# A change to a kernel

A Trainium2 kernel in raw Bass. Each change is traced through the code before it is run; then its result is given, and at the end why.

## The inputs

From the reference program:

~~~python
D_MODEL = 1024
BATCH = 1
SEQ = 256
DEPTH = 2
GRID_W = 64
CTX_LEN = 256
N_EVEN = (DEPTH + 1) // 2
N_ODD = DEPTH // 2
MIX_WIDTH = D_MODEL
DA_HEADS = 4
DA_DK = 64
DA_DV = 2 * DA_DK
MLA_HEADS = 4
MLA_NOPE = 128
MLA_ROPE = 64
MLA_V = 128
MLA_Q_LORA = 256
MLA_KV_LORA = 128
EV_IN = 3 * DA_HEADS * 2 * DA_DK + MLA_Q_LORA + MLA_KV_LORA + MLA_ROPE
NA_HEADS = 16
NA_DH = 64
NA_KH = 8
NA_KW = 16
D_FF = -(-8 * D_MODEL // (3 * 256)) * 256
ROPE_THETA = 10000.0
Q_BLOCK = 128
EPS = 1e-6
NEG_INF = -1e30
CHUNK = 64
PE_DIM = 256
M_HEADS = 4
M_DK = 256
M_DV = 256
M_QK = M_HEADS * M_DK
M_V = M_HEADS * M_DV
CONV_K = 4
R_HEADS = 4
R_DK = 256
R_DV = 512
R_QK = R_HEADS * R_DK
R_V = R_HEADS * R_DV
ROPE_BASE = 10000.0
D_FF_2 = 4 * D_MODEL
IN_SIZES = (M_QK, M_QK, M_V, M_V, M_HEADS, M_HEADS, R_QK, R_QK, R_V, R_V, D_MODEL, D_MODEL)
N_IN = M_QK * 2 + M_V * 2 + M_HEADS * 2 + R_QK * 2 + R_V * 2 + D_MODEL * 2
F_GATE_OFFSET = M_QK * 2 + M_V * 2 + M_HEADS
def setup_inputs(seed=0):
    out = dict(first_inputs(seed))
    for name, value in second_inputs(seed + 1).items():
        if name != "x":
            out[name + "_2"] = value
    return out
def setup_inputs(seed=0):
    import zlib
    import numpy as np
    out = dict(_drawn_inputs(seed))
    spreads = {}
    factors = {'da_q_g': 5.784,
     'da_k_g': 5.042,
     'da_lq1': 200.0,
     'da_lk1': 3.212,
     'da_lq2': 3.305,
     'mla_q_a_g': 8.0,
     'mla_kv_a_g': 5.48,
     'mla_q_g': 8.0,
     'mla_k_g': 8.0,
     'mla_kr_g': 8.0,
     'na_q_g': 8.0,
     'na_k_g': 8.0,
     'na_rpb': 5.832,
     'conv_b_2': 8.0,
     'm_norm_g_2': 3.234,
     'r_norm_g_2': 3.182,
     'b_ff2_2': 3.392,
     'norm3_g_2': 21.02,
     'b_ff1_2': 3.148}
    for name, (base, spread) in spreads.items():
        noise = np.random.default_rng([zlib.crc32(name.encode()), seed]).standard_normal(out[name].shape)
        drawn = base * np.exp(spread * noise) if base else spread * noise
        out[name] = __import__('jax').numpy.asarray(drawn.astype(out[name].dtype))
    for name, factor in factors.items():
        out[name] = (out[name] * factor).astype(out[name].dtype)
    return out
~~~

## The kernel

This version passes the check below. Parts that the changes do not touch are left out, as marked.

~~~python
import itertools
from contextlib import ExitStack
import numpy as np
import concourse.bass as bass
from concourse import mybir
ALU = mybir.AluOpType
ACT = mybir.ActivationFunctionType
F32 = mybir.dt.float32
F32R = mybir.dt.float32r
AX_X = mybir.AxisListType.X
P = 128
D = 1024
KD = D // P
SEQ = 256
TX = SEQ // P
GRID_W = 64
DA_H, DA_DK, DA_DV = 4, 64, 128
ML_H, ML_NOPE, ML_ROPE, ML_V = 4, 128, 64, 128
ML_QL, ML_KVL = 256, 128
ML_QK = ML_NOPE + ML_ROPE
NA_H, NA_DH, NA_KH, NA_KW = 16, 64, 8, 16
# ... lines 22 to 29 left out
NC_ = 512
KC = 4
CHUNK = KC * NC_
# ... lines 33 to 38 left out
MOD_SEQ = [(l, j) for l in range(2) for part in MOD_PARTS[l] for j in part]
# ... lines 40 to 42 left out
RING = 4
HI_RING = 3
# ... lines 45 to 53 left out
    at, out = 0, {}
# ... lines 55 to 66 left out
    half = DA_DK // 2
# ... lines 68 to 86 left out
class Event:
    def __init__(self, sem, name, plan):
        self.sem, self.name, self.plan, self.count = sem, name, plan, 0
    def now(self, *step, by=1):
        self.count += by
        self.plan[(self.name, step)] = self.count
        return self.sem, by
    def after(self, *step):
        return self.sem, self.plan.get((self.name, step), 1)
# ... lines 96 to 102 stand in the diff
    phases = {}
    da, mla, na = [], [], []
    for h in range(DA_H):
        for t in range(4):
            k0, nk = (0, 512) if t < TX else (256, 256)
            da.append(dict(scores=[[(v["dqT"][64 * i:64 * i + 64, h, t * P:(t + 1) * P],
                                     v["dkT"][64 * i:64 * i + 64, h, k0:k0 + nk])] for i in range(2)],
                           nk=nk, dv=DA_DV,
                           value=[v["zv"][:, (k0 // P) + j, h * 128:(h + 1) * 128] for j in range(nk // P)],
# ... lines 112 to 132 left out
def build_program(nc, plan, ins, out):
    x_d, ctx_d, chunks_d, cols_d, rows_d, tabs_d, modb_d, rel_d, brows_d, bgate_d, wgate_d, nrows_d, pT_d = ins
    ctx = ExitStack()
    with ctx:
# ... lines 137 to 154 left out
        wlo_, _ = place("w_lo", RING * CHUNK, F32R, raw_at)
        whi_, _ = place("w_hi", HI_RING * CHUNK, F32R)
        xhi_, xhi_at = place("x_hi", 4096, F32R)
        xlo_, xlo_at = place("x_lo", 4096, F32R)
        free_a, _ = place("free_a", 4096, F32, xhi_at)
        free_b, _ = place("free_b", 4096, F32, xlo_at)
        X_ = place("X", 4 * D)[0]
        X = X_[:, :].rearrange("p (w k t) -> p w k t", w=2, k=KD)
        xn_, xn_at = place("xn", 4 * D)
        xnr_, _ = place("xn_r", 4 * D, F32R, xn_at)
        G, g_at = place("G", 4096)
        G_r, _ = place("G_r", 4096, F32R, g_at)
        SCR, scr_at = place("SCR", 2048)
        SCR_r, _ = place("SCR_r", 2048, F32R, scr_at)
# ... lines 169 to 175 left out
        pT = place("pT", 512)[0]
# ... lines 177 to 180 left out
        stat = place("stat", 216)[0]
        small = place("small", 64)[0]
# ... lines 183 to 185 left out
        BIGR, _ = place("BIGR", n_big, F32R, big_at)
# ... lines 187 to 189 left out
        PS = ctx.enter_context(nc.psum_tensor("PS", [P, 8, 512], F32))
        def col(name):
            return colt[:, cs[name][0]:cs[name][1]]
        def row(name):
            return rowt[:, rs[name][0]:rs[name][1]]
        def tab(name, parts=P):
            return tabt[0:parts, ts[name][0]:ts[name][1]]
        ident = tab("ident")
        def pair_of(t, n, k):
            return tuple(a[:, 0:k * n].rearrange("p (k t) -> p k t", k=k) for a in t)
        hT = {4: pair_of((xhi_, xlo_), 512, KD), 2: pair_of((xhi_, xlo_), 256, KD)}
# ... lines 201 to 206 left out
        xn = xn_[:, :].rearrange("p (t d) -> p t d", t=4)
        big = lambda a, n: BIG[:, a:a + n]
        bigr = lambda a, n: BIGR[:, a:a + n]
        zq, zk, zv = (big(2048 * i, 2048).rearrange("p (t c) -> p t c", t=4) for i in range(3))
        zc = big(6144, 4 * EV_C).rearrange("p (t c) -> p t c", t=4)
        ev_out = [zc, zq, zk, zv]
        q_l0 = big(8448, 3072).rearrange("p (t c) -> p t c", t=4)
        k_l0, mv_l0 = (G[:, 2048 * i:2048 * i + 2048].rearrange("p (t h d) -> p t h d", t=4, h=4) for i in range(2))
        v = {"zv": zv, "y4": xn, "mv": mv_l0}
        v["dqT"] = free_b[:, 0:2048].rearrange("p (h t) -> p h t", h=4)
        v["dkT"] = free_b[:, 2048:4096].rearrange("p (h t) -> p h t", h=4)
        v["qnT"] = big(0, 2048).rearrange("p (h t) -> p h t", h=4)
        v["knT"] = big(2048, 2048).rearrange("p (h t) -> p h t", h=4)
        v["qrT"] = big(6144, 1024).rearrange("p (h t) -> p h t", h=2)
        v["krT"] = big(7936, 512)
# ... lines 222 to 232 stand in the diff
        v["nv"] = big(6144, 4096).rearrange("p (t c) -> p t c", t=4)
        v["nqT"] = pair_of((bigr(10240, 2048), SCR_r), 256, 8)
# ... lines 235 to 239 left out
        units = attention_units(v)
# ... lines 241 to 245 left out
        mv = free_a[:, 2048:4096].rearrange("p (t c) -> p t c", t=2)
# ... lines 247 to 269 left out
        stored = ev("stored")
        stored_s = ev("stored_s")
        squared = ev("squared")
        acted = ev("acted")
        turned = ev("turned")
        copied_v, copied_s = ev("copied_v"), ev("copied_s")
        x_ready, sums_ready, root_ready, normed = ev("x_ready"), ev("sums_ready"), ev("root_ready"), ev("normed")
# ... lines 277 to 283 left out
        pre_turn = ev("pre_turn")
        scored, max_ready, exp_ready, probs_ready = ev("scored"), ev("max_ready"), ev("exp_ready"), ev("probs_ready")
        probs_turned, probsT_ready, attended, y_out = ev("probs_turned"), ev("probsT_ready"), ev("attended"), ev("y_out")
        y_ready = ev("y_ready")
# ... lines 288 to 296 left out
        def copy_plan():
            plan_ = {}
            def add(key, nb, tiles, dst, width=P, kind="plain"):
# ... lines 300 to 307 stand in the diff
            add("qr", 2, 4, lambda b: v["qrT"][:, b, :])
            add("kn", 4, 4, lambda b: v["knT"][:, b, :])
            add("y0", 8, 4, parts(hT[4]), kind="parts")
            add("naq", 8, 2, parts(v["nqT"]), kind="parts")
            add("nak", 8, 4, parts(v["nkT"]), kind="parts")
            for l in range(2):
                add(("ym", l), 8, 2, parts(ymT), kind="parts")
                add(("yr", l), 16, 2, parts(yrT), kind="parts")
                add(("mg", l), 8, 2, parts(hT_b), kind="parts")
            return plan_
        copies = copy_plan()
# ... lines 319 to 327 stand in the diff
            return col(key[0])[:, key[1] * 8 + k:key[1] * 8 + k + 1]
        def hT_of(key):
# ... lines 330 to 338 left out
        def _(pe):
# ... lines 340 to 370 left out
            def tokens(pair):
                return lambda kt, t: tuple(a[:, kt, t * P:(t + 1) * P] for a in pair)
# ... lines 373 to 447 left out
            def updated(st, l):
                return lambda j, i: x_ready.after(st, l, j, i)
# ... lines 450 to 474 left out
                def between(kg):
                    if left and left.pop(0):
                        sum_of_squares(key, 2, True)
# ... lines 478 to 480 left out
                def between(kg):
                    hook = hooks.get(next(count))
                    if hook:
                        hook()
                return between
            def turn(key, nb, tiles, src, ready=None, b0=0):
                kind = copies[key][4]
                for b in range(b0, b0 + nb):
                    bank = turn_bank(key, b)
                    claim(bank)
                    for t in range(tiles):
                        if ready and b == b0:
                            pe.wait_ge(*ready(t))
                        mm = pe.transpose(PS[:, bank, t * P:(t + 1) * P], src(b, t), ident)
# ... lines 495 to 500 stand in the diff
                for b in range(nb):
                    bank = turn_bank(key, b)
# ... lines 503 to 509 left out
            def await_copies(key, nb):
                pe.wait_ge(*copied_v.after(key, (nb - 1) // 2 * 2))
                if nb > 1:
# ... lines 513 to 523 stand in the diff
                    for i, mats in enumerate(d["scores"]):
                        for m, (a, b) in enumerate(mats):
                            mm = pe.matmul(PS[:, s + i, 0:d["nk"]], a, b, start=m == 0, stop=m == len(mats) - 1)
# ... lines 527 to 562 stand in the diff
                def scores(u):
                    s = pair_banks(u)[0]
                    claim(s, s + 1)
                    for x, y in ((0, 0), (0, 1), (1, 0)):
                        for i, (a, b) in enumerate(us[u]["scores"]):
                            mm = pe.matmul(PS[:, s + i, :], a[x], b[y], start=x == y, stop=x == 1, skip_group_check=True)
                    mm.then_inc(*scored.now("na", u))
                    reader[s] = reader[s + 1] = exp_ready.after("na", u)
                def turn_probs(u, i):
                    b = pair_banks(u)[1][i]
                    pe.wait_ge(*probs_ready.after("na", u, i))
                    claim(b)
                    for j in range(4):
                        keys = slice(j * P, (j + 1) * P)
                        mm = pe.transpose(PS[:, b, keys], probs["na"][:, u % 2, i, keys], ident)
                    mm.then_inc(*probs_turned.now("na", u, i))
                    reader[b] = probsT_ready.after("na", u, i)
# ... lines 580 to 639 left out
            def mod_end(l, part):
                mod_turn()
                reader[4] = mod_stored.after(l, part)
# ... lines 643 to 646 left out
            def lora(st, first, k_tiles, width):
                c, w = take_chunk(st, 0, 1)
                for t in range(4):
# ... lines 650 to 656 left out
                    ends(mm, c, st, 0, t)
# ... lines 658 to 697 stand in the diff
                tiles_of = ("ffn", l)
                first_u = 1 if l else 2
                n0 = 0
                for part, n in enumerate(FF_PARTS[l]):
                    project_feat("ffn_in", l, n, hT[tiles], n0=n0, tiles_of=tiles_of, between=between, width=width,
                                 freed=lambda j, i: (unit_acted if i < first_u else stored).after("ffn_in", l, j, i))
# ... lines 704 to 716 left out
            for _ in range(4):
# ... lines 718 to 725 stand in the diff
            swiglu(0, 4)
            root_of_squares(("mix", 1), 4)
            project_tok("od_q", 1, 2, KD, tokens(hT[4]), 1, tiles_of=("mix", 1))
            project_tok("od_kv", 1, 4, KD, tokens(hT[4]), 2)
            pe.wait_ge(*pre_turn.after("na"))
# ... lines 731 to 931 left out
        def _(act):
            def link(ins, e=act_chain, *key):
                ins.then_inc(*e.now(*key))
                act.wait_ge(e.sem, e.count)
# ... lines 936 to 938 left out
            def split_to(last):
                while state["split"] < min(last + 1, len(chunks)):
                    i = state["split"]
                    n = chunks[i]
                    state["split"] += 1
                    act.wait_ge(*w_in[n % RING].after(n))
                    if i >= HI_RING:
                        act.wait_ge(*projected.after("used", chunks[i - HI_RING]))
                    act.activation(w_hi[:, i % HI_RING, :], ring[:, n % RING, :], ACT.Copy).then_inc(*hi_ready.now(n))
# ... lines 948 to 953 left out
            def copy_turned(key, b0=0, nb=None):
# ... lines 955 to 962 stand in the diff
                        act.wait_ge(*turned.after(key, b))
                        act.activation(dst(b)[0], src, ACT.Copy).then_inc(*copied_s.now(key, b))
            def square(key, tiles, k):
                acc, _, sq = sums[tiles]
# ... lines 967 to 969 left out
                act.activation(dst.rearrange("p (w t) -> p w t", t=256), X[:, 0:tiles // 2, k, :],
                               ACT.Square).then_inc(*x_squared.now(key, k))
# ... lines 972 to 1014 left out
            def root(key, n, d):
# ... lines 1016 to 1046 stand in the diff
                def exps(u):
                    s = pair_banks(u)[0]
                    for i in range(2):
                        act.wait_ge(*max_ready.after("na", u, i))
                        if u >= 2:
                            act.wait_ge(*probs_turned.after("na", u - 2, i))
                        k = 2 * (u % 4) + i
                        act.activation(probs["na"][:, u % 2, i, :], PS[:, s + i, :], ACT.Exp,
                                       bias=stat[:, 192 + k:193 + k],
                                       accum_out=stat[:, 200 + k:201 + k]).then_inc(*exp_ready.now("na", u, i))
                    exp_ready.alias("na", u)
                def copy_probs(u):
                    for i, b in enumerate(pair_banks(u)[1]):
                        act.wait_ge(*probs_turned.after("na", u, i))
                        act.activation(probT[:, u % 2, i, :], PS[:, b, :], ACT.Copy).then_inc(*probsT_ready.now("na", u, i))
# ... lines 1062 to 1067 left out
            def modulation(n):
                act.wait_ge(*projected.after("mod", n))
                if n >= 4:
                    act.wait_ge(*mod_turned.after(n - 4))
                act.activation(mod_rows_of(n), PS[:, 5 + n % MOD_BANKS, :], ACT.Copy).then_inc(*mod_rows.now(n))
# ... lines 1073 to 1108 left out
            root("ckv", 4, 128)
            split_to(first_ev + 3)
# ... lines 1111 to 1158 stand in the diff
                square(("ffn", 0), 4, k)
                if k == 3:
# ... lines 1161 to 1314 left out
        def _(dve):
            def link(ins, e=vec_chain, *key):
                ins.then_inc(*e.now(*key))
                dve.wait_ge(e.sem, e.count)
# ... lines 1319 to 1321 left out
            def lo_to(last):
                while made[0] < min(last + 1, len(chunks)):
                    i = made[0]
                    made[0] += 1
                    c = chunks[i]
                    dve.wait_ge(*hi_ready.after(c))
                    dve.tensor_tensor(w_lo[:, c % RING, :], ring[:, c % RING, :], w_hi[:, i % HI_RING, :].bitcast(F32),
                                      ALU.subtract).then_inc(*lo_ready.now(c))
# ... lines 1330 to 1420 left out
            def group_rms(key, x4, sq, gains, by_act=False):
                rms_sums(key, x4, sq, by_act)
                rms_scale(key, x4, gains)
            def rope(x5, t, tmp):
# ... lines 1425 to 1434 left out
                dve.tensor_tensor(x1, a, b, ALU.subtract)
# ... lines 1436 to 1454 stand in the diff
                    link(dve.scalar_tensor_tensor(r, stat[:, o:o + 1], neg_lam, r, ALU.mult, ALU.mult))
# ... lines 1456 to 1479 stand in the diff
                    s = pair_banks(u)[0]
                    if u == len(us) // 2:
                        dve.wait_ge(*rel_in[1].after())
                    dve.wait_ge(*scored.after("na", u))
                    for i in range(2):
                        near = PS[:, s + i, 0:256]
                        link(dve.tensor_tensor(near, near, us[u]["bias"][:, i, :], ALU.add))
# ... lines 1487 to 1489 left out
                def norms(u):
                    for i in range(2):
                        o, r = 200 + 2 * (u % 4) + i, 208 + 2 * (u % 4) + i
                        dve.wait_ge(*exp_ready.after("na", u, i))
                        link(dve.reciprocal(stat[:, r:r + 1], stat[:, o:o + 1]))
                        p = probs["na"][:, u % 2, i, :]
                        dve.tensor_scalar(p, p, stat[:, r:r + 1], None, ALU.mult).then_inc(*probs_ready.now("na", u, i))
                def outs(u):
                    pair, q = us[u]["out"]
                    dve.wait_ge(*attended.after("na", u))
                    split([a[:, pair, q] for a in yT_na], PS[:, pair_banks(u)[2], 0:P]).then_inc(*y_out.now("na", u))
# ... lines 1501 to 1625 left out
            def ev_store(j):
                store("ev_in", 0, 1, 2, lambda j, g: ev_out[j][:, 2 * g:2 * g + 2, :], j)
# ... lines 1628 to 1633 stand in the diff
            group_rms("cq", zc[:, :, 0:256].unsqueeze(2), ev_scratch, [(0, 1, row("mla_q_a_g"))])
# ... lines 1635 to 1642 left out
            def da_rms(key, z, gain):
                by_head = z.rearrange("p t (g d) -> p t g d", d=64)
                for g in range(2):
# ... lines 1646 to 1652 stand in the diff
            ev_store(1)
# ... lines 1654 to 1696 stand in the diff
            swiglu(0, 4, ("mix", 1))
            norm_mod(("mix", 1), 4, 2, None, lambda k: lo_for("ffn_out", 0, 5) if k == 3 else None)
            store("od_q", 1, 2, 1, lambda j, g: nq[:, :, j * 512:(j + 1) * 512])
            dve.wait_ge(stored.sem, stored.count)
# ... lines 1701 to 1703 left out
            dve.wait_ge(stored.sem, stored.count)
# ... lines 1705 to 2002 left out
def weight_chunks(w):
    k, n = w.shape
    kg, nb = -(-k // (KC * P)), -(-n // NC_)
    full = np.zeros((kg * KC * P, nb * NC_), w.dtype)
    full[:k, :n] = w
    return full.reshape(kg, KC, P, nb, NC_).transpose(3, 0, 2, 1, 4).reshape(nb * kg, P, CHUNK)
# ... lines 2009 to 2020 left out
def lay_out(i):
    chunks = []
    mod_w = [weight_chunks(i["mod_w"][l]) for l in range(2)]
    mods = [mod_w[l][2 * j + kg][None] for l, j in MOD_SEQ for kg in range(2)]
    def mod_next(n):
        chunks.extend(mods[:n])
        del mods[:n]
    def among(weights, every):
        for n, w in enumerate(weights):
            chunks.append(w[None])
            if n % every == every - 1:
                mod_next(every)
    for l in range(2):
# ... lines 2034 to 2043 stand in the diff
        n0 = 0
        for n in FF_PARTS[l]:
# ... lines 2046 to 2063 left out
        for half in (slice(0, 2048), slice(2048, 4096)):
# ... lines 2065 to 2095 left out
    for _ in range(2):
        nc = bacc.Bacc("TRN2", target_bir_lowering=False, num_devices=1, dynamic_dma_scratch_size=2048)
        ins = [nc.dram_tensor(n + "_in", a.shape, F32, kind="ExternalInput").ap() for n, a in zip(NAMES, arrays)]
# ... lines 2099 to 2102 left out
~~~

## The check

Each version is built for the chip and then run in the instruction-level simulator with its race detector on. The run must end, and the outputs must be finite and agree with the reference within bounds. A version can fail by a data race, a semaphore race, a deadlock, NaN or inf, wrong values, a read of memory that it has not written, or a refusal by the build. The simulator fills memory that was never written with NaN and refuses most reads of bytes that still belong to an earlier tile. The race detector takes semaphore waits and drains, with what follows from them, as order. Queue order serves between TensorE's matmuls and transposes, except in the row-tile case below; on another engine it does not order a compute instruction's write after an earlier compute instruction's read, whatever the distance. It also counts as data races, when nothing orders them, two engines on one PSUM bank and 32-partition quadrant, reads included; two matmuls from different row tiles of one tiling mode into one bank and quadrant; and two Pool instructions in which different Q7 cores both read or both write the same 16 partitions, the cores being counted from each operand's start partition. A wait on an engine's compute instruction covers its earlier compute instructions. Most reads of SBUF or PSUM bytes last written under another tensor's name are refused, padding included.

## Change 1, to the kernel above

~~~diff
--- before.py
+++ after.py
@@ -96,7 +96,21 @@
     def alias(self, *step):
         self.plan[(self.name, step)] = self.count
 def attention_banks(ph, u):
-    return (2 + 2 * (u % 3), 0, 1, u % 3) if ph == "da" else (4 + u % 4, u % 2, 2 + u % 2, u % 4)
+    return (2 * (u % 2), 6, 7, u % 3) if ph == "da" else (4 + u % 2, 6, 7, u % 4)
+def attention_steps():
+    steps = [("da", 0), ("da", 1)]
+    d = 2
+    for m in range(4 * ML_H):
+        for _ in range(2 if m < 3 else 1):
+            if d < 4 * DA_H:
+                steps.append(("da", d))
+                d += 1
+        steps.append(("mla", m))
+    return steps
+def stat_cols(ph, u):
+    if ph == "mla":
+        return 176 + u % 4, 180 + u % 4, 184 + u % 4
+    return 192 + 2 * (u % 4), 200 + 2 * (u % 4), 212 + u % 4
 def pair_banks(u):
     return 4 + 2 * (u % 2), (0, 1), 2 + u % 2
 def attention_units(v):
@@ -222,11 +236,12 @@
         cT = pair_of((xnr_[:, 0:1536], xnr_[:, 1536:3072]), 512, 3)
         ev_scratch = xn_[:, 3072:4096]
         mod_row_bufs = [SCR[:, :], big(8192, 2048)]
+        uq_squares = [big(4096, 1536), SCR[:, 0:1536]]
         probs = {"da": free_a[:, 0:3072].rearrange("p (b i k) -> p b i k", b=3, i=2),
-                 "mla": free_a[:, 0:2048].rearrange("p (b i k) -> p b i k", b=4, i=1),
+                 "mla": G[:, 0:2048].rearrange("p (b i k) -> p b i k", b=4, i=1),
                  "na": big(0, 2048).rearrange("p (b i k) -> p b i k", b=2, i=2)}
         mix4 = free_a[:, 3072:4096].rearrange("p (b k) -> p b k", b=2)
-        probsT = {"da": SCR[:, 0:1024], "mla": free_a[:, 3072:4096], "na": X_[:, 2048:4096]}
+        probsT = {"da": SCR[:, 0:1024], "mla": SCR[:, 1024:2048], "na": X_[:, 2048:4096]}
         squares = free_b
         nq = big(0, 2048).rearrange("p (t c) -> p t c", t=2)
         nk_ = big(2048, 4096).rearrange("p (t c) -> p t c", t=4)
@@ -300,8 +315,8 @@
                 plan_[key] = (nb, tiles, width, dst, kind)
             def parts(pair):
                 return lambda b: (pair[0][:, b, :], pair[1][:, b, :])
-            add("daq", 4, 4, lambda b: v["dqT"][:, b, :])
-            add("dak", 4, 4, lambda b: v["dkT"][:, b, :])
+            add("daq", 4, 4, lambda b: v["dqT"][:, b, :], kind="one")
+            add("dak", 4, 4, lambda b: v["dkT"][:, b, :], kind="one")
             add("mlac", 3, 4, parts(cT), kind="parts")
             add("mlakr", 1, 4, lambda b: v["krT"])
             add("qn", 4, 4, lambda b: v["qnT"][:, b, :])
@@ -319,9 +334,14 @@
         def turn_bank(key, b):
             if key in ("mlac", "mlakr"):
                 return (4, 5, 7)[b]
+            if key in ("daq", "dak"):
+                return 6 + b % 2
+            if key == "y0":
+                return b % 4
             return (4, 5, 0, 1)[b % 4] if key[0] == "ym" else 4 + b % 4
         def mod_rows_of(n):
-            return mod_row_bufs[0 if n < 3 else 1][:, (n % 4) * 512:(n % 4) * 512 + 512]
+            at = (0, 512, 1536)[n] if n < 3 else (n % 4) * 512
+            return mod_row_bufs[0 if n < 3 else 1][:, at:at + 512]
         def gain_of(key, k):
             if key == "out":
                 return col("fin_g")[:, k:k + 1]
@@ -495,6 +515,8 @@
                     mm.then_inc(*turned.now(key, b))
                     if kind == "plain":
                         reader[bank] = (copied_s if b % 2 else copied_v).after(key, b)
+                    elif kind == "one":
+                        reader[bank] = copied_s.after(key, b)
                     else:
                         reader[bank] = copied_v.after(key, b)
             def turn_halves(key, nb, src):
@@ -513,11 +535,10 @@
                     pe.wait_ge(*copied_s.after(key, nb // 2 * 2 - 1))
             def copied(key, n=KD):
                 return lambda kg: copied_v.after(key, min(KC * kg + KC, n) - 1)
-            def attend(ph):
-                us = units[ph]
-                probT = probsT[ph].rearrange("p (b k) -> p b k", b=2)
-                def scores(u):
-                    d = us[u]
+            def attend(at_start, at_step):
+                probT = {ph: probsT[ph].rearrange("p (b k) -> p b k", b=2) for ph in ("da", "mla")}
+                def scores(ph, u):
+                    d = units[ph][u]
                     s = attention_banks(ph, u)[0]
                     n = len(d["scores"])
                     claim(*range(s, s + n))
@@ -527,36 +548,39 @@
                     mm.then_inc(*scored.now(ph, u))
                     for i in range(n):
                         reader[s + i] = exp_ready.after(ph, u)
-                def turn_probs(u):
+                def turn_probs(ph, u):
                     _, b, _, slot = attention_banks(ph, u)
                     pe.wait_ge(*(exp_ready if ph == "mla" else probs_ready).after(ph, u))
                     claim(b)
-                    for j in range(us[u]["nk"] // P):
+                    for j in range(units[ph][u]["nk"] // P):
                         keys = slice(j * P, (j + 1) * P)
                         prob = mix4[:, u % 2, :] if ph == "da" else probs[ph][:, slot, 0, :]
                         mm = pe.transpose(PS[:, b, keys], prob[:, keys], ident)
                     mm.then_inc(*probs_turned.now(ph, u))
                     reader[b] = probsT_ready.after(ph, u)
-                def values(u):
-                    d = us[u]
+                def values(ph, u):
+                    d = units[ph][u]
                     b = attention_banks(ph, u)[2]
                     pe.wait_ge(*probsT_ready.after(ph, u))
                     claim(b)
                     n = d["nk"] // P
                     for j in range(n):
-                        pT_, val = probT[:, u % 2, j * P:(j + 1) * P], d["value"][j]
+                        pT_, val = probT[ph][:, u % 2, j * P:(j + 1) * P], d["value"][j]
                         mm = pe.matmul(PS[:, b, 0:P], pT_, val, start=j == 0, stop=j == n - 1)
                     mm.then_inc(*attended.now(ph, u))
                     reader[b] = y_out.after(ph, u)
-                scores(0)
-                scores(1)
-                for u in range(len(us)):
-                    if u + 2 < len(us):
-                        scores(u + 2)
-                    if u >= 1:
-                        values(u - 1)
-                    turn_probs(u)
-                values(len(us) - 1)
+                steps = attention_steps()
+                scores(*steps[0])
+                scores(*steps[1])
+                at_start()
+                for i, step in enumerate(steps):
+                    if i + 2 < len(steps):
+                        scores(*steps[i + 2])
+                    if i >= 1:
+                        values(*steps[i - 1])
+                    turn_probs(*step)
+                    at_step(i)
+                values(*steps[-1])
             def attend_pairs():
                 us = units["na"]
                 probT = probsT["na"].rearrange("p (b i k) -> p b i k", b=2, i=2)
@@ -658,40 +682,57 @@
                     reader[2 * pair] = reader[2 * pair + 1] = stored_s.after(st, 0, t, 0)
                 used(c)
             def even_mixer():
-                def ev_in(j, tiles_of=None, between=lambda kg: mod_chunk()):
-                    project_tok("ev_in", 0, 1, KD, tokens(hT[4]), 2, n0=j, tiles_of=tiles_of, between=between,
+                def ev_in(j, mods, tiles_of=None):
+                    project_tok("ev_in", 0, 1, KD, tokens(hT[4]), 2, n0=j, tiles_of=tiles_of, between=mods,
                                 width=NC_ if j else EV_C)
-                ev_in(0, ("mix", 0))
-                ev_in(1)
+                def mods(first, second):
+                    def between(kg):
+                        for _ in range((first, second)[kg]):
+                            mod_chunk()
+                    return between
+                ev_in(0, mods(1, 2), ("mix", 0))
+                ev_in(1, mods(2, 2))
                 pe.wait_ge(*pre_turn.after("mla_c"))
                 turn("mlac", 3, 4, lambda b, t: zc[:, t, b * P:(b + 1) * P])
                 turn_halves("mlakr", 1, lambda b, t, half: zc[:, t, 384:448])
-                ev_in(2)
+                ev_in(2, mods(1, 2))
                 pe.wait_ge(*copied_v.after("mlac", 2))
                 pe.wait_ge(*copied_s.after("mlac", 2))
                 lora("uq", 0, 2, 384)
                 mod_chunk()
                 lora("ukv", 2, 1, 512)
                 mod_chunk()
-                ev_in(3)
-                mod_chunk()
-                mod_chunk()
-                mod_end(0, 1)
-                pe.wait_ge(*pre_turn.after("da"))
+                pe.wait_ge(*pre_turn.after("daq"))
                 turn("daq", 4, 4, lambda b, t: zq[:, t, b * P:(b + 1) * P])
-                turn("dak", 4, 4, lambda b, t: zk[:, t, b * P:(b + 1) * P])
-                await_copies("daq", 4)
-                await_copies("dak", 4)
-                attend("da")
-                pe.wait_ge(*pre_turn.after("mla_q"))
-                heads = q_l0.rearrange("p t (h d) -> p t h d", h=4)
-                turn("qn", 4, 4, lambda b, t: heads[:, t, b, 0:128])
-                turn_halves("qr", 2, lambda b, t, half: heads[:, t, 2 * b + half, 128:192])
-                turn("kn", 4, 4, lambda b, t: k_l0[:, t, b, :])
-                await_copies("mlakr", 1)
-                for k in ("qn", "qr", "kn"):
-                    await_copies(k, copies[k][0])
-                attend("mla")
+                def turn_dak(kg):
+                    if kg == 0:
+                        mod_end(0, 1)
+                        pe.wait_ge(*pre_turn.after("dak"))
+                        turn("dak", 4, 4, lambda b, t: zk[:, t, b * P:(b + 1) * P])
+                ev_in(3, turn_dak)
+                pe.wait_ge(*copied_s.after("daq", 3))
+                pe.wait_ge(*copied_s.after("dak", 3))
+                def turn_latent():
+                    pe.wait_ge(*pre_turn.after("mla_q"))
+                    heads = q_l0.rearrange("p t (h d) -> p t h d", h=4)
+                    turn("qn", 4, 4, lambda b, t: heads[:, t, b, 0:128])
+                    turn_halves("qr", 2, lambda b, t, half: heads[:, t, 2 * b + half, 128:192])
+                    pe.wait_ge(*pre_turn.after("mla_k"))
+                    turn("kn", 4, 4, lambda b, t: k_l0[:, t, b, :])
+                    await_copies("mlakr", 1)
+                    for k in ("qn", "qr", "kn"):
+                        await_copies(k, copies[k][0])
+                def turn_y(b0, nb):
+                    if b0 == 0:
+                        pe.wait_ge(*y_ready.after("ev", 0))
+                    for b in range(b0, b0 + nb):
+                        turn("y0", 1, 4, lambda b, t: xn[:, t, b * P:(b + 1) * P], b0=b,
+                             ready=lambda t: y_out.after("mla", 4 * (b - 4) + 3) if b >= 4 else y_ready.after("ev", 0))
+                def at_step(i):
+                    if i in (29, 30, 31):
+                        turn_y(2 * (i - 29), 2)
+                attend(turn_latent, at_step)
+                turn_y(6, 2)
             def swiglu(l, tiles):
                 width = tiles * P
                 between = None if l else mod_row
@@ -718,8 +759,6 @@
                 mod_chunk()
             mod_end(0, 0)
             even_mixer()
-            pe.wait_ge(*y_ready.after("ev", 0))
-            turn("y0", KD, 4, lambda b, t: xn[:, t, b * P:(b + 1) * P], ready=lambda t: y_out.after("mla", 15))
             project_feat("w_out", 0, 2, hT[4], width=512, freed=updated("w_out", 0), need=copied("y0"), between=mod_row)
             mod_end(0, 2)
             root_of_squares(("ffn", 0), 4)
@@ -955,8 +994,8 @@
                 blocks, tiles, width, dst, kind = copies[key]
                 for b in range(b0, b0 + (nb or blocks)):
                     src = PS[:, turn_bank(key, b), 0:tiles * P]
-                    if kind == "plain":
-                        if b % 2:
+                    if kind in ("plain", "one"):
+                        if b % 2 or kind == "one":
                             act.wait_ge(*turned.after(key, b))
                             act.activation(dst(b), src, ACT.Copy).then_inc(*copied_s.now(key, b))
                     elif kind == "parts":
@@ -1016,31 +1055,32 @@
                 act.wait_ge(*sums_ready.after(key))
                 link(act.activation(stat[:, 64:64 + n], stat[:, 0:n], ACT.Sqrt, bias=eps, scale=1.0 / d),
                      root_ready, key)
-            def attend(ph, at_unit=None):
-                us = units[ph]
-                probT = probsT[ph].rearrange("p (b k) -> p b k", b=2)
-                def exps(u):
-                    d = us[u]
+            def attend(at_start, at_step):
+                probT = {ph: probsT[ph].rearrange("p (b k) -> p b k", b=2) for ph in ("da", "mla")}
+                def exps(ph, u):
+                    d = units[ph][u]
                     s, _, _, slot = attention_banks(ph, u)
+                    top, total, _ = stat_cols(ph, u)
                     act.wait_ge(*max_ready.after(ph, u))
                     for i in range(len(d["scores"])):
-                        k = 2 * (u % 4) + i
                         ins = act.activation(probs[ph][:, slot, i, 0:d["nk"]], PS[:, s + i, 0:d["nk"]], ACT.Exp,
-                                             bias=stat[:, 192 + k:193 + k],
-                                             accum_out=stat[:, 200 + k:201 + k])
+                                             bias=stat[:, top + i:top + i + 1],
+                                             accum_out=stat[:, total + i:total + i + 1])
                     ins.then_inc(*exp_ready.now(ph, u))
-                def copy_probs(u):
+                def copy_probs(ph, u):
+                    nk = units[ph][u]["nk"]
                     act.wait_ge(*probs_turned.after(ph, u))
-                    act.activation(probT[:, u % 2, 0:us[u]["nk"]], PS[:, attention_banks(ph, u)[1], 0:us[u]["nk"]],
+                    act.activation(probT[ph][:, u % 2, 0:nk], PS[:, attention_banks(ph, u)[1], 0:nk],
                                    ACT.Copy).then_inc(*probsT_ready.now(ph, u))
-                exps(0)
-                exps(1)
-                for u in range(len(us)):
-                    copy_probs(u)
-                    if u + 2 < len(us):
-                        exps(u + 2)
-                    if at_unit:
-                        at_unit(u)
+                steps = attention_steps()
+                exps(*steps[0])
+                exps(*steps[1])
+                at_start()
+                for i, step in enumerate(steps):
+                    copy_probs(*step)
+                    if i + 2 < len(steps):
+                        exps(*steps[i + 2])
+                    at_step(i)
             def attend_pairs():
                 us = units["na"]
                 probT = probsT["na"].rearrange("p (b i k) -> p b i k", b=2, i=2)
@@ -1111,48 +1151,63 @@
             root("kr", 4, 64)
             split_to(first_ev + 4)
             copy_turned("mlac")
+            def square_part(key, j, z, g):
+                act.wait_ge(*stored.after("ev_in", 0, j, g))
+                act.activation(ev_scratch, z[:, 2 * g:2 * g + 2, :].rearrange("p t c -> p (t c)"),
+                               ACT.Square).then_inc(*squared.now((key, g)))
+            square_part("daq", 1, zq, 0)
             root(("daq", 0), 16, 64)
             split_to(first_ev + 5)
+            square_part("daq", 1, zq, 1)
             root(("daq", 1), 16, 64)
+            modulation(1)
             split_to(first_ev + 6)
+            square_part("dak", 2, zk, 0)
             root(("dak", 0), 16, 64)
             for t in range(4):
-                if t == 2:
-                    split_to(first_ev + 7)
-                    root(("dak", 1), 16, 64)
                 act.wait_ge(*projected.after("uq", 0, t, 0))
                 act.activation(q_l0[:, t, :].rearrange("p (s n) -> p s n", s=2), PS[:, 2 * (t % 2):2 * (t % 2) + 2, 0:384],
                                ACT.Copy).then_inc(*stored_s.now("uq", 0, t, 0))
-            split_to(first_ev + 8)
+                if t == 1:
+                    split_to(first_ev + 7)
+            act.wait_ge(*stored_s.after("uq", 0, 3, 0))
+            for part in range(2):
+                act.activation(uq_squares[part], q_l0[:, 2 * part:2 * part + 2].rearrange("p t c -> p (t c)"),
+                               ACT.Square).then_inc(*squared.now("mlaq", part))
+            square_part("dak", 2, zk, 1)
             for t in range(4):
                 act.wait_ge(*projected.after("ukv", 0, t, 0))
                 pair = PS[:, 2 * (t % 2):2 * (t % 2) + 2, :].rearrange("p s (h a d) -> p s h a d", h=2, a=2)
                 for a, dst in ((0, k_l0), (1, mv_l0)):
                     ins = act.activation(dst[:, t].rearrange("p (s h) d -> p s h d", s=2), pair[:, :, :, a, :], ACT.Copy)
                 ins.then_inc(*stored_s.now("ukv", 0, t, 0))
-            modulation(1)
+                if t == 0:
+                    root(("dak", 1), 16, 64)
+            split_to(first_ev + 8)
+            modulation(2)
+            copy_turned("daq")
             act.wait_ge(*stored_s.after("ukv", 0, 3, 0))
-            act.activation(xn_[:, 0:3072], q_l0.rearrange("p t c -> p (t c)"), ACT.Square).then_inc(*squared.now("mlaq"))
+            act.activation(xn_[:, 0:2048], k_l0.rearrange("p t h d -> p (t h d)"), ACT.Square).then_inc(*squared.now("mlak"))
             split_to(first_ev + 9)
             root("mlaq", 16, 192)
-            act.activation(xn_[:, 0:2048], k_l0.rearrange("p t h d -> p (t h d)"), ACT.Square).then_inc(*squared.now("mlak"))
+            copy_turned("dak")
             root("mlak", 16, 128)
-            modulation(2)
-            split_to(first_ev + 11)
             act.wait_ge(*lam_logit.after())
             act.activation(small[:, 20:22], small[:, 18:20], ACT.Exp).then_inc(*lam_exp.now())
-            copy_turned("daq")
-            copy_turned("dak")
-            attend("da")
-            copy_turned("qn")
-            copy_turned("qr")
-            copy_turned("kn")
-            def dao_root(u):
-                if u in range(2, 14, 3):
-                    root(("dao", u // 3), 4, 128)
-            attend("mla", dao_root)
+            def copy_latent():
+                copy_turned("qn")
+                copy_turned("qr")
+                copy_turned("kn")
+            def at_step(i):
+                if i in (4, 8):
+                    split_to(first_ev + 9 + i // 4)
+                if i in (11, 27):
+                    root(("dao", i // 16), 8, 128)
+                if i in (29, 30, 31):
+                    copy_turned("y0", 2 * (i - 29), 2)
+            attend(copy_latent, at_step)
             first = place_of[plan["first chunk", "w_out", 0]]
-            copy_turned("y0")
+            copy_turned("y0", 6, 2)
             split_to(first + 2)
             for k in range(KD):
                 act.wait_ge(*x_ready.after("w_out", 0, k // 4, k % 4))
@@ -1436,19 +1491,19 @@
                 link(dve.tensor_tensor(x2, c, d, ALU.add))
             def halves(x3):
                 return x3.rearrange("p g (r h j) -> p g r h j", r=2, h=2)
-            def attend(ph, at_unit=None):
-                us = units[ph]
-                def maxes(u):
-                    d, s = us[u], attention_banks(ph, u)[0]
+            def attend(at_start, at_step):
+                def maxes(ph, u):
+                    d, s = units[ph][u], attention_banks(ph, u)[0]
                     n = len(d["scores"])
                     dve.wait_ge(*scored.after(ph, u))
-                    o = 192 + 2 * (u % 4)
-                    dve.tensor_reduce(stat[:, o:o + n], PS[:, s:s + n, 0:d["nk"]], AX_X, ALU.max,
+                    top = stat_cols(ph, u)[0]
+                    dve.tensor_reduce(stat[:, top:top + n], PS[:, s:s + n, 0:d["nk"]], AX_X, ALU.max,
                                       negate=True).then_inc(*max_ready.now(ph, u))
-                def norms(u):
+                def norms(ph, u):
                     if ph == "mla":
                         return
-                    o, r, nk = 200 + 2 * (u % 4), stat[:, 212 + u % 4:213 + u % 4], us[u]["nk"]
+                    _, o, r = stat_cols(ph, u)
+                    r, nk = stat[:, r:r + 1], units[ph][u]["nk"]
                     slot = attention_banks(ph, u)[3]
                     dve.wait_ge(*exp_ready.after(ph, u))
                     link(dve.reciprocal(r, stat[:, o + 1:o + 2]))
@@ -1456,24 +1511,26 @@
                     dve.scalar_tensor_tensor(mix4[:, u % 2, 0:nk], probs[ph][:, slot, 1, 0:nk], r,
                                              probs[ph][:, slot, 0, 0:nk], ALU.mult, ALU.add
                                              ).then_inc(*probs_ready.now(ph, u))
-                def outs(u):
-                    d, b = us[u], attention_banks(ph, u)[2]
-                    o, r = 200 + 2 * (u % 4), stat[:, 212 + u % 4:213 + u % 4]
+                def outs(ph, u):
+                    d, b = units[ph][u], attention_banks(ph, u)[2]
+                    _, o, r = stat_cols(ph, u)
+                    r = stat[:, r:r + 1]
                     dve.wait_ge(*exp_ready.after(ph, u))
                     link(dve.reciprocal(r, stat[:, o:o + 1]))
                     dve.wait_ge(*attended.after(ph, u))
                     dve.tensor_scalar(d["out"], PS[:, b, 0:d["dv"]], r, None, ALU.mult).then_inc(*y_out.now(ph, u))
-                maxes(0)
-                maxes(1)
-                for u in range(len(us)):
-                    norms(u)
-                    if u + 2 < len(us):
-                        maxes(u + 2)
-                    if u >= 1:
-                        outs(u - 1)
-                    if at_unit:
-                        at_unit(u)
-                outs(len(us) - 1)
+                steps = attention_steps()
+                maxes(*steps[0])
+                maxes(*steps[1])
+                at_start()
+                for i, step in enumerate(steps):
+                    norms(*step)
+                    if i + 2 < len(steps):
+                        maxes(*steps[i + 2])
+                    if i >= 1:
+                        outs(*steps[i - 1])
+                    at_step(i)
+                outs(*steps[-1])
             def attend_pairs():
                 us = units["na"]
                 def maxes(u):
@@ -1628,6 +1685,7 @@
             for name, factor in (("da_out_g", 1.0 - LAM_INIT), ("da_q_g", DA_DK ** -0.5), ("mla_q_g", ML_QK ** -0.5),
                                  ("na_q_g", NA_DH ** -0.5)):
                 link(dve.tensor_scalar(row(name), row(name), factor, None, ALU.mult))
+            link(dve.tensor_tensor(row("mla_q_g")[:, 0:128], row("mla_q_g")[:, 0:128], row("mla_k_g"), ALU.mult))
             lo_to(ev + 2)
             ev_store(0)
             dve.wait_ge(stored.sem, stored.count)
@@ -1646,7 +1704,7 @@
                     if g:
                         lo_to(ev + (7 if key == "dak" else 5))
                     part = by_head[:, 2 * g:2 * g + 2]
-                    rms_sums((key, g), part, ev_scratch)
+                    rms_sums((key, g), part, ev_scratch, by_act=True)
                     rms_scale((key, g), part, [(0, 8, gain)])
                 for t in range(TX):
                     rope(halves(by_head[:, t]), t, ev_scratch)
@@ -1654,43 +1712,58 @@
             copy_turned("mlac")
             copy_turned("mlakr")
             da_rms("daq", zq, row("da_q_g"))
+            link(dve.memset(small[:, 16:17], 0.0), pre_turn, "daq")
             lo_to(ev + 6)
             ev_store(2)
-            dve.wait_ge(stored.sem, stored.count)
             da_rms("dak", zk, row("da_k_g"))
-            link(dve.memset(small[:, 16:17], 0.0), pre_turn, "da")
+            link(dve.memset(small[:, 16:17], 0.0), pre_turn, "dak")
             qh = q_l0.rearrange("p t (g d) -> p t g d", g=4)
             lo_to(ev + 8)
-            rms_sums("mlaq", qh, xn_, by_act=True)
+            for part in range(2):
+                dve.wait_ge(*squared.after("mlaq", part))
+                ins = dve.tensor_reduce(stat[:, 8 * part:8 * part + 8], uq_squares[part].rearrange("p (n d) -> p n d", d=192),
+                                        AX_X, ALU.add)
+            link(ins, sums_ready, "mlaq")
             lo_to(ev + 9)
             rms_scale("mlaq", qh, [(0, 4, row("mla_q_g"))])
             for t in range(TX):
                 rope(halves(qh[:, t, :, 128:192]), t, ev_scratch)
-            group_rms("mlak", k_l0, xn_, [(0, 4, row("mla_k_g"))], by_act=True)
             link(dve.memset(small[:, 16:17], 0.0), pre_turn, "mla_q")
-            ev_store(3)
-            lo_to(ev + 11)
-            modulation(0, 1)
+            group_rms("mlak", k_l0, xn_, [], by_act=True)
+            link(dve.memset(small[:, 16:17], 0.0), pre_turn, "mla_k")
             dve.wait_ge(*lam_exp.after())
             link(dve.tensor_tensor(small[:, 22:23], small[:, 21:22], small[:, 20:21], ALU.subtract))
             link(dve.tensor_scalar(neg_lam, small[:, 22:23], -LAM_INIT, None, ALU.add))
-            copy_turned("daq")
-            copy_turned("dak")
-            attend("da")
-            for k in ("qn", "qr", "kn"):
-                copy_turned(k)
+            modulation(0, 1)
+            ev_store(3)
             yd = xn[:, :, 0:512].rearrange("p t (g d) -> p t g d", g=4)
-            def dao(u):
-                h = u // 3
-                if u in range(1, 13, 3):
-                    rms_sums(("dao", h), yd[:, :, h:h + 1], free_b)
-                if u in range(3, 15, 3):
-                    h -= 1
-                    rms_scale(("dao", h), yd[:, :, h:h + 1], [(0, 1, row("da_out_g"))])
-                    if h == 3:
-                        link(dve.memset(small[:, 16:17], 0.0), y_ready, "ev", 0)
-            attend("mla", dao)
-            copy_turned("y0")
+            def copy_latent():
+                for k in ("qn", "qr", "kn"):
+                    copy_turned(k)
+            def dao_sums(h):
+                sq = pT[:, :].rearrange("p (t d) -> p t d", t=4)
+                link(dve.tensor_tensor(sq, yd[:, :, h], yd[:, :, h], ALU.mult))
+                link(dve.tensor_reduce(stat[:, 4 * (h % 2):4 * (h % 2) + 4], sq, AX_X, ALU.add), sums_ready, ("dao", h // 2))
+            def dao_scale(part):
+                dve.wait_ge(*root_ready.after(("dao", part)))
+                link(dve.reciprocal(stat[:, 128:136], stat[:, 64:72]))
+                for h in range(2):
+                    for t in range(4):
+                        o, r = yd[:, t, 2 * part + h, :], stat[:, 128 + 4 * h + t:129 + 4 * h + t]
+                        ins = dve.scalar_tensor_tensor(o, o, r, row("da_out_g"), ALU.mult, ALU.mult)
+                link(ins, y_ready, "ev", 0) if part else link(ins)
+            def at_step(i):
+                if i in (4, 10, 18, 26):
+                    dve.wait_ge(*y_out.after(*attention_steps()[i - 1]))
+                    dao_sums((4, 10, 18, 26).index(i))
+                if i in (12, 28):
+                    dao_scale(i // 16)
+                if i in (6, 9):
+                    lo_to(ev + 8 + i // 3)
+                if i in (29, 30, 31):
+                    copy_turned("y0", 2 * (i - 29), 2)
+            attend(copy_latent, at_step)
+            copy_turned("y0", 6, 2)
             steps = {(0, 0): 12, (1, 0): 13, (1, 1): 14}
             residual("w_out", 0, 2, 0, ("ffn", 0), lambda j, i: lo_to(ev + steps.get((j, i), 0)))
             norm_mod(("ffn", 0), 4, 2, (0, 2), lambda k: lo_to(ev + 15) if k == 5 else None)
@@ -2034,10 +2107,11 @@
         if l == 0:
             mod_next(8)
             ev_w = i["ev_w_in"][0]
-            among(np.concatenate([weight_chunks(ev_w[:, 1536:]), weight_chunks(ev_w[:, 0:1024])]), 1)
+            for n, w in enumerate(np.concatenate([weight_chunks(ev_w[:, 1536:]), weight_chunks(ev_w[:, 0:1024])])):
+                chunks.append(w[None])
+                mod_next((1, 2, 2, 2, 1, 2)[n])
             among(np.concatenate([flat_chunk(i["mla_w_uq"][0]), flat_chunk(i["mla_w_ukv"][0])]), 1)
-            among(weight_chunks(ev_w[:, 1024:1536]), 1)
-            mod_next(2)
+            chunks.append(weight_chunks(ev_w[:, 1024:1536]))
         else:
             chunks.append(weight_chunks(i["od_w_in"][0]))
         among(weight_chunks(i["w_out"][l]), 2)
~~~

### Trace

1. The hunks in diff order.
- `attention_banks`: da scores move to banks 0-3, mla scores to 4-5, turns to 6, values to 7. `attention_steps` interleaves the phases; `stat_cols` gives mla columns 176-187.
- Buffers: `uq_squares` in BIG 4096:5632 and SCR 0:1536; mla `probs` move to G, its `probsT` to SCR 1024:2048.
- `copy_plan`: daq and dak become kind "one", with every block copied by ScalarE.
- `turn_bank`: daq/dak use 6 and 7, y0 uses 0-3. `mod_rows_of`: n=2 moves to SCR 1536.
- PE `turn`: kind "one" waits on `copied_s`. PE `attend` runs over the merged steps.
- `even_mixer`: modulation chunks are redistributed; `turn("daq", ...)` moves before `ev_in(3, turn_dak)`, and dak goes inside it.
- The old y0 turn goes. ScalarE gains `square_part`, earlier modulation and `at_step`.
- VectorE `attend` is merged; `da_rms` uses `by_act=True`; the mlak gain folds into `mla_q_g`; dao squares go to `pT`.
- `lay_out`: modulation chunk order changes.

2. The step list by hand: indices 0-3 are da0-da3, 4 is mla0, 5-6 da4-da5, 7 mla1, 10 mla2, 11 da8, 25 da15, 26-31 mla10-mla15, 32 in all. `dao_sums` runs at 4, 10, 18 and 26; the preceding steps are da3, da7, da11 and da15, which end the four heads. The explicit `y_out` wait precedes the squares. ScalarE takes the roots at 11 and 27, VectorE scales at 12 and 28. The counts agree.

3. Can the three engines lock up in a middle trip, i=11? PE issues scores(13), which need exp of da7 and so are free. values(10) needs `probsT_ready` of mla2 and, for bank 7, `y_out` of da7. VectorE gives that at trip 10, after maxes(12), whose scores PE issued at trip 10. turn_probs(11) needs da8 probabilities from trip 11's `norms`. No cycle appears.

4. Does the scalar r get overwritten while `norms` still reads it, when the next step is mla and `norms` returns at once? The unlinked mix instruction reads r at trip i. In that same trip `outs(*steps[i - 1])` makes a linked reciprocal, and the wait on it covers earlier VectorE instructions. At i=0 the next step is da1, whose `norms` links. Closed. `mix4[:, u % 2]` is reused only after an `attended` wait, which covers the older transpose.

5. Does mla `probs` in G destroy `k_l0`, which is the same G 0:2048? exps(mla0) runs at ScalarE trip 2, after `copy_turned("kn")`. That waits for turned block 3, and PE's last read of `k_l0` is there. Closed.

6. Chunk order: PE takes 1,2 then 2,2 then 1,2 modulation chunks, then one after uq and one after ukv, 12 in all. `lay_out` gives (1,2,2,2,1,2), then one after each latent chunk, then two `ev_in(3)` chunks. These match. Whether modulation row n=1 is turned before `uq_squares[1]` overwrites SCR 512:1024 depends on `mod_chunk`, whose body is left out.

7. Squares by ScalarE: `square_part("daq", 1, zq, 0)` waits `stored.after("ev_in", 0, j, g)`, and `squared.now((key, g))` has the step that `rms_sums((key, g), ...)` would look up. `ev_scratch` is rewritten for g=1 only after `root(("daq", 0), ...)`, hence after the reduction. For dak the store follows VectorE's rope on daq. The printed lines order these uses.

8. Is the destination of the early daq copies free? `add("daq", 4, 4, lambda b: v["dqT"][:, b, :], kind="one")` writes `v["dqT"] = free_b[:, 0:2048]`, which this diff does not alter. `free_b` is placed by `place("free_b", 4096, F32, xlo_at)`, over the bytes of `x_lo`. `hT[4]` is `pair_of((xhi_, xlo_), 512, KD)`, so x_lo is fully used: k tile kt occupies columns 512·kt to 512·kt+511. Thus dqT block 0 is k tile 0 of x_lo, block 3 is k tile 3, and dkT covers k tiles 4-7.

9. Who still reads x_lo? `ev_in` calls `project_tok("ev_in", 0, 1, KD, tokens(hT[4]), ...)`, and `tokens` returns `tuple(a[:, kt, t * P:(t + 1) * P] for a in pair)`, both halves. In the old text daq and dak were turned after `ev_in(3)`, so the overlay was safe. Now PE runs `turn("daq", ...)` first and calls `ev_in(3, turn_dak)` afterwards. The projection's body is left out, but it is handed the low half, and w_lo exists beside w_hi for the same split products.

10. Could the copies happen to come after the reads? For daq the banks are 6,7,6,7. Before block 2, PE claims bank 6, whose reader is `copied_s.after("daq", 0)`; before block 3 it claims bank 7 with `copied_s.after("daq", 1)`. Therefore ScalarE has already written free_b 0:1024 when PE passes on to `ev_in(3)`. ScalarE's `copy_turned("daq")` needs only turned blocks and stands after `modulation(2)`, which needs PE work before the turn. So on every schedule, the first low-half reads of k tiles 0 and 1 meet bytes last written as `free_b`, holding rotated queries. Nothing printed rewrites x_lo between.

11. Blocks 2 and 3 have no wait before `ev_in(3)` kg 0: their `copied_s` is waited for by dak's claims in `turn_dak`, after that kg. ScalarE's writes to k tiles 2 and 3 therefore also race PE's reads there. Before kg 1, dak blocks 0 and 1 have overwritten k tiles 4 and 5 as well. The race concerns later k tiles than those of step 10.

12. Remaining places. The dao squares in `pT` rest on that buffer being free then; its loads and uses are left out. y0 writes x_hi/x_lo from trip 29: block 0 lands on free_a 0:512 and free_b 0:512, and the da units ended at trip 25, so those operands are dead.

13. Weighing: the interleave itself holds. The certain fault is the overlay: dqT occupies x_lo while `ev_in(3)` still has to read x_lo. The check refuses most reads of bytes last written under another tensor's name, and claims on banks 6 and 7 force that state before the first such read. The race on blocks 2 and 3 comes behind it, and wrong values would follow if neither were caught. The expected failure is a refused read of x_lo in `ev_in(3)`.

Verdict before the run: it reads memory that it has not written, or goes out of bounds (chance of passing: 4 in 100).

### Result

The version read memory that it had not written, or went out of bounds.

~~~text
RuntimeError: Attempt to read data for sbuf tensor x_lo_53 (id: 11) accessed memory that's potentially conflicting with
  - free_b_55 (line 167, 
~~~

## Trying a fix

Steps 8 to 10 found it: the message refuses a read of `x_lo_53` where `free_b_55` (line 167, then cut) conflicts, the pair those steps name. The repair here delays each query and key turn until `ev_in(3)` has read the k tiles beneath it.

~~~diff
--- before.py
+++ after.py
@@ -703,12 +703,12 @@
                 lora("ukv", 2, 1, 512)
                 mod_chunk()
-                pe.wait_ge(*pre_turn.after("daq"))
-                turn("daq", 4, 4, lambda b, t: zq[:, t, b * P:(b + 1) * P])
-                def turn_dak(kg):
+                def turn_daq(kg):
                     if kg == 0:
                         mod_end(0, 1)
-                        pe.wait_ge(*pre_turn.after("dak"))
-                        turn("dak", 4, 4, lambda b, t: zk[:, t, b * P:(b + 1) * P])
-                ev_in(3, turn_dak)
+                        pe.wait_ge(*pre_turn.after("daq"))
+                        turn("daq", 4, 4, lambda b, t: zq[:, t, b * P:(b + 1) * P])
+                ev_in(3, turn_daq)
+                pe.wait_ge(*pre_turn.after("dak"))
+                turn("dak", 4, 4, lambda b, t: zk[:, t, b * P:(b + 1) * P])
                 pe.wait_ge(*copied_s.after("daq", 3))
                 pe.wait_ge(*copied_s.after("dak", 3))
~~~

After kg 0, k tiles 0-3 of x_lo are spent, and dqT covers exactly those; dkT waits until kg 1 is issued. Each `turned` wait covers the earlier matmuls. ScalarE copies daq before `split_to(first_ev + 9)` and dak after it, so kg 1 gets its weights without a cycle. The hook likely follows its group's matmuls. Faults hidden later, in the merged attention or the use of `pT`, are the larger risk. Chance of passing: 72 in 100.

The patched version passed the check.

The patch cures the fault: the turns now follow the last reads of the k tiles they replace. The pass, in the simulator and not on a chip, bears out the forecast's guess at the left-out projection body, that the hook follows its group's matmuls. It gives up part of an overlap: daq is turned after kg 0 and dak after kg 1.

## Why change 1 failed

The deciding rule is the check's: most reads of bytes last written under another tensor's name are refused. In the passing kernel both turns stood after `ev_in(3)`, when `x_lo` was dead. A chip would be harmed too: by the code's placement, queries replace part of the low half of the activations, and the projection would come out wrong (not run).

The trace in hindsight. Step 10 decided it, resting on the overlay in step 8 and the read in step 9. One false detail, harmless: step 12 says "the da units ended at trip 25". Step 25 is da15, but `values(*steps[i - 1])` and its `outs` run in trip 26, still before trip 29. A recount gives the trace's 32 steps, 12 modulation chunks and 512 columns per block.

Step 9 rested on the left-out projection body; the message settles that the low half is read. Step 11's race rested on the left-out place of the `between` call and was not reached; the patched version does not have it, since daq is turned after kg 0 and dak after the whole of `ev_in(3)`. Step 6's question about modulation row 1 and step 12's about `pT` rest on left-out lines. The code they concern also stands in the patched version, which passed.

To carry over. When a change moves a producer earlier to overlap phases, look up the placed address of its destination and list every later read of the old contents of those bytes. Each such read must be ordered before the new write. With nothing to order them there is a race, and bank claims can even force the write first, as here.
